# A change to a kernel

A Trainium2 kernel in Tile. Each change is traced through the code before it is run; then its result is given, and at the end why.

## The inputs

From the reference program:

~~~python
D_MODEL = 1024
BATCH = 1
SEQ = 256
DEPTH = 2
N_MIXERS = 4
HEADS_PER_GROUP = 4
GROUP_WIDTH = D_MODEL // N_MIXERS
HD = GROUP_WIDTH // HEADS_PER_GROUP
MIX_WIDTH = N_MIXERS * GROUP_WIDTH
NSA_HEADS = HEADS_PER_GROUP
NSA_CMP_LEN = 32
NSA_CMP_STRIDE = 16
NSA_CMP_HIDDEN = 4 * HD
NSA_SEL_LEN = 64
NSA_TOPK = 16
NSA_WINDOW = 512
DIFF_HEADS = HEADS_PER_GROUP
DIFF_QK_DIM = HD // 2
DIFF_V_DIM = HD
GLA_HEADS = HEADS_PER_GROUP
GLA_DK = HD // 2
GLA_DV = HD
GLA_GATE_RANK = 16
GLA_TAU = 16.0
HG_HEADS = HEADS_PER_GROUP
HG_DK = HD
HG_DV = HD
CHUNK = 64
Q_BLOCK = 128
D_FF = 7 * D_MODEL // 2
N_EXPERTS = 8
TOP_K = 2
D_FF_EXPERT = 7 * D_MODEL // 2
PLE_DIM = 256
EPS = 1e-6
NEG = -1e30
BIG = 1e30
IN_COLS = sum(IN_SPLITS)
kernel_name = 'hybrid_nsa_diff_gla_hgrn2_moe_block'
~~~

The reference program's inputs, by name, type and shape:

~~~text
x: float32 [1, 256, 1024]
p: float32 [2, 1, 256, 256]
norm_attn: float32 [2, 1024]
w_in: float32 [2, 1024, 3228]
w_out: float32 [2, 1024, 1024]
nsa_cmp_pos: float32 [2, 2, 32, 64]
nsa_cmp_w1: float32 [2, 2, 2048, 256]
nsa_cmp_w2: float32 [2, 2, 256, 64]
nsa_qk_gain: float32 [2, 4, 64]
diff_qk_gain: float32 [2, 2, 32]
diff_lambda: float32 [2, 4, 32]
diff_norm: float32 [2, 64]
gla_w_gate2: float32 [2, 16, 128]
gla_b_gate: float32 [2, 128]
gla_norm: float32 [2, 64]
hgrn_lb_logits: float32 [2, 256]
hgrn_norm: float32 [2, 64]
norm_ffn: float32 [2, 1024]
ffn_w_gate: float32 [1, 1024, 3584]
ffn_w_up: float32 [1, 1024, 3584]
ffn_w_down: float32 [1, 3584, 1024]
moe_router: float32 [1, 1024, 8]
moe_w_gate: float32 [1, 8, 1024, 3584]
moe_w_up: float32 [1, 8, 1024, 3584]
moe_w_down: float32 [1, 8, 3584, 1024]
ple_norm: float32 [2, 1024]
ple_w_gate: float32 [2, 1024, 1024]
ple_w_proj: float32 [2, 256, 1024]
~~~

## The kernel

This version passes the check below. Parts that the changes do not touch are left out, as marked.

~~~python
# ... lines 1 to 5 stand in the diff
from concourse import mybir
from concourse._compat import with_exitstack
F32 = mybir.dt.float32
F32R = mybir.dt.float32r
BF16 = mybir.dt.bfloat16
U8 = mybir.dt.uint8
I32 = mybir.dt.int32
# ... lines 13 to 15 left out
AX = mybir.AxisListType
P = 128
D = 1024
NK = D // P
DEPTH = 2
EPS = 1e-6
NEG = -1e30
N_EXP = 8
NB = 7
RAW = 2048
PAR = {}
_o = 0
for _n, _w in (("lam", 128), ("dn", 64), ("gn", 64), ("rn", 64), ("lb", 512), ("cg", 6), ("pos", 32),
               ("w2", 256), ("wg2", 128), ("router", 64)):
    PAR[_n] = slice(_o, _o + _w)
    _o += _w
# ... lines 32 to 65 stand in the diff
    def act_copy(o, i, scale=1.0):
        S.activation(o, i, AF.Copy, scale=scale)
# ... lines 68 to 76 stand in the diff
                plan.extend((A["ffn_gu"][2 * f2], A["ffn_gu"][2 * f2 + 1], A["ffn_dn"][f2]))
        else:
            gu = [(e, b) for e in range(N_EXP) for b in range(NB)]
            for n, (e, b) in enumerate(gu):
                plan.extend(A["moe_gu"][e, b, t] for t in range(4))
                if n:
                    e1, b1 = gu[n - 1]
                    plan.extend(A["moe_dn"][e1, 2 * b1 + t] for t in range(2))
            plan.extend(A["moe_dn"][N_EXP - 1, 2 * (NB - 1) + t] for t in range(2))
# ... lines 86 to 91 left out
    def load_next():
        if at[0] < len(plan):
            src = plan[at[0]]
# ... lines 95 to 99 left out
    def pop():
        while at[0] < min(at[1] + BUFS["raw"] - 1, len(plan)) or at[0] <= at[1]:
            load_next()
        at[1] += 1
        return ring.pop(0)
    def split(x, o_hi, o_lo):
        act_copy(o_hi, x)
        V.tensor_tensor(o_lo, x, f(o_hi), op=ALU.subtract)
    def pop_split():
        r = pop()
        n = r.shape[1]
        hi, lo = T("hi", [P, RAW], F32R)[:, :n], T("lo", [P, RAW], F32R)[:, :n]
        split(r, hi, lo)
        return hi, lo
    def mm3(o, lh, ll, rh, rl, start, stop):
        PE.matmul(o, lh, rh, start=start, stop=False)
        PE.matmul(o, lh, rl, start=False, stop=False)
        PE.matmul(o, ll, rh, start=False, stop=stop)
    def mm(o, l, r, start=True, stop=True):
        PE.matmul(o, l, r, start=start, stop=stop, skip_group_check=True)
    h = sb.tile([P, 2, D], F32, name="h")
    for t in range(2):
        nc.sync.dma_start(h[:, t, :], A["x"][t])
    cf = sb.tile([P, NCF], F32, name="cf")
    nc.sync.dma_start(cf, A["const_f"])
    one = sb.tile([P, 1], F32, name="one")
    V.memset(one, 1.0)
# ... lines 127 to 133 stand in the diff
        V.tensor_scalar(r[:n], ss[:n], EPS, None, op0=ALU.add)
# ... lines 135 to 141 stand in the diff
    def norm(g, cn):
        xh, xl = T("x", [P, NK, 256], F32R), T("x", [P, NK, 256], F32R)
        for t in range(2):
            ss = T("sm", [P, 1])
            S.activation(cn[:, t, :], h[:, t, :], AF.Square, scale=1.0 / 32.0, accum_out=ss)
            rs = rstd(ss, P, 1)
            V.scalar_tensor_tensor(cn[:, t, :], h[:, t, :], rs, g, op0=ALU.mult, op1=ALU.mult)
            transposed(cn, t, xh, xl)
        return xh, xl
    def transposed(x, t, xh, xl):
        for q in range(2):
            pt = PS("c", [P, 4, P])
            for c in range(4):
                transpose(pt[:, c, :], x[:, t, (4 * q + c) * P:(4 * q + c + 1) * P])
# ... lines 156 to 170 stand in the diff
                k = k0 + kk
                mm3(acc[t], xh[:, k, t * P:(t + 1) * P], xl[:, k, t * P:(t + 1) * P],
                    wh[:, kk, n0:n0 + n], wl[:, kk, n0:n0 + n], first and kk == 0, last and kk == nk - 1)
    def full_product(xh, xl):
        acc = [PS("w", [P, 2, 512]) for _ in range(2)]
        for q in range(4):
            wh, wl = pop_split()
            wh = wh.rearrange("p (k n) -> p k n", k=2)
            wl = wl.rearrange("p (k n) -> p k n", k=2)
            order = [(t, kk, n) for t in range(2) for kk in range(2) for n in range(2)]
            for t, kk, n in order:
                k = 2 * q + kk
                mm3(acc[t][:, n, :], xh[:, k, t * P:(t + 1) * P], xl[:, k, t * P:(t + 1) * P],
# ... lines 184 to 190 stand in the diff
        if i == 0:
            late_consts()
# ... lines 193 to 199 stand in the diff
            acc = PS("w", [P, 2, 512])
            for q in range(2):
                wh, wl = pop_split()
                wh = wh.rearrange("p (k n) -> p k n", k=4)
                wl = wl.rearrange("p (k n) -> p k n", k=4)
                tokens_x_w([acc[:, t, :424] for t in range(2)], xh, xl, 4 * q, 4, wh, wl, 0, 424,
                           q == 0, q == 1)
            if g4 == 0:
                act_copy(uA, acc[:, :, :284])
# ... lines 209 to 214 left out
        v_slc, v_win, d_v, g_v, r_i = 0, 64, 128, 384, 640
# ... lines 216 to 235 left out
        S.activation(e1, e1, AF.Exp, scale=-1.0)
        S.activation(e1, e1, AF.Ln, bias=one)
        ls = T("S4", [P, 2, 396])
        V.tensor_scalar(ls, z, 0.0, None, op0=ALU.min)
        V.tensor_tensor(ls, ls, e1, op=ALU.subtract)
        V.tensor_tensor(z[:, :, :256], ls[:, :, :256], z[:, :, :256], op=ALU.subtract)
        kp = T("S2", [P, 2, 256])
# ... lines 243 to 257 left out
        lh, ll = T("S4", [P, 2, 396], F32R), T("S4", [P, 2, 396], F32R)
        split(ls, lh, ll)
        def c_pair():
            wh, wl = pop_split()
            wh = wh.rearrange("p (k n) -> p k n", k=NK)
            wl = wl.rearrange("p (k n) -> p k n", k=NK)
            o = PS("c", [P, 2, 256])
            for c in range(2):
                for k in range(NK):
# ... lines 267 to 323 stand in the diff
        Xc = T("S4", [P, 2, 16, 32])
        G.memset(Xc, 0.0)
        for j in range(2):
            for s in range(2):
                rows = slice(64 * s, 64 * s + 64)
                srcv = bass.AP(tensor=pd.tensor, offset=pd[rows, j, s:s + 1].offset,
                               ap=[pd[rows].ap[0], (2, 16), (16, 15)])
                pos = par[rows, PAR["pos"]][:, j * 16:(j + 1) * 16].unsqueeze(2).to_broadcast([64, 16, 15])
                V.tensor_tensor(Xc[rows, j, :, :15], srcv, pos, op=ALU.add)
# ... lines 333 to 356 left out
        V.tensor_tensor(vbd, pcv[:, 1, :].unsqueeze(1).to_broadcast([P, 4, 64]),
                        cb[:, CB["bd"]].rearrange("p (h d) -> p h d", d=64), op=ALU.mult)
        kc2 = T("S1", [P, 2, 64])
        ssk = T("sm", [P, 1])
        S.activation(kc2[:32, 0, :], pcv[:32, 0, :], AF.Square, scale=0.125, accum_out=ssk[:32])
        rsk = rstd(ssk, 32, 1)
        V.tensor_scalar(kc2[:32], pcv[:32, 0, :].unsqueeze(1).to_broadcast([32, 2, 64]), rsk[:32], None,
                        op0=ALU.mult)
        pkc = PS("c", [P, 32])
# ... lines 366 to 454 stand in the diff
            S.activation(s2, po, AF.Square, scale=0.125)
            ss = T("sm", [P, 4])
            V.tensor_reduce(ss, s2, axis=AX.X, op=ALU.add)
            rs = rstd(ss, P, 4)
            V.tensor_tensor(osl, po, rs.unsqueeze(2).to_broadcast([P, 4, 64]), op=ALU.mult)
            if m == 1:
                V.tensor_tensor(osl, osl, ngain.unsqueeze(1).to_broadcast([P, 4, 64]), op=ALU.mult)
# ... lines 462 to 494 stand in the diff
                for a in range(4):
                    transpose(pt[:, a, :], p[:, a, kb * P:(kb + 1) * P])
                s = T("S2", [P, 4, P])
                if kb == 0:
                    act_copy(s, pt)
# ... lines 500 to 520 stand in the diff
            pt = PS("c", [P, P])
            transpose(pt, p.rearrange("p a b -> p (a b)"))
            pT = T("S1", [P, P])
            V.tensor_copy(pT, pt)
            po = PS("c", [P, 4, 64])
# ... lines 526 to 539 stand in the diff
        le = T("sm", [P, 2])
        V.tensor_reduce(le, lt, axis=AX.X, op=ALU.add)
        S.activation(le, le, AF.Exp)
# ... lines 543 to 563 stand in the diff
        mh, ml = T("x", [P, NK, 256], F32R), T("x", [P, NK, 256], F32R)
        for t in range(2):
            transposed(mix, t, mh, ml)
        acc = full_product(mh, ml)
        for t in range(2):
# ... lines 569 to 574 stand in the diff
        if i == 0:
            ffn(xh, xl)
        else:
            moe(cn, xh, xl, par)
        if tap:
            tap(i, "h2", h)
        pT = T("S2", [P, 2, 256])
        nc.scalar.dma_start(pT, A["p"][i])
        pTh, pTl = T("S2", [P, 2, 256], F32R), T("S2", [P, 2, 256], F32R)
        split(pT, pTh, pTl)
        wh, wl = pop_split()
        wh = wh.rearrange("p (k n) -> p k n", k=2)
        wl = wl.rearrange("p (k n) -> p k n", k=2)
# ... lines 588 to 597 left out
        g_attn = gain_row("norm_attn", i + 1) if i + 1 < DEPTH else None
        acc = full_product(xh, xl)
# ... lines 600 to 609 left out
    def lower_bound(par):
        l0, l1 = par[:, PAR["lb"]][:, :256], par[:, PAR["lb"]][:, 256:]
        m = T("S1", [P, 256])
        V.tensor_tensor(m, l0, l1, op=ALU.max)
        pq = T("S2", [P, 2, 256])
# ... lines 615 to 619 left out
        V.tensor_tensor(pq, pq, m.unsqueeze(1).to_broadcast([P, 2, 256]), op=ALU.mult)
# ... lines 621 to 624 left out
    def ffn(xh, xl):
        acc = [PS("w", [P, 2, 512]) for _ in range(2)]
        pend = []
        def down(f0):
            wh, wl = pop_split()
            wh = wh.rearrange("p (k n) -> p k n", k=2)
            wl = wl.rearrange("p (k n) -> p k n", k=2)
# ... lines 632 to 659 left out
    def moe(cn, xh, xl, par):
        rh, rl = T("sm2", [P, 64], F32R), T("sm2", [P, 64], F32R)
        split(par[:, PAR["router"]], rh, rl)
        pl = PS("c", [P, 2, 8])
# ... lines 664 to 669 left out
        mx = sb.tile([P, 2, 8], F32, name="mx")
# ... lines 671 to 676 left out
        iota8 = cf[:, CF["iota8"]]
# ... lines 678 to 696 left out
        tri, ones = cb[:, CB["tri"]], cb[:, CB["ones"]]
# ... lines 698 to 707 left out
        V.tensor_scalar(over, most, float(P), None, op0=ALU.is_gt)
        ch, cl = T("x", [P, 2, D], F32R), T("x", [P, 2, D], F32R)
        for t in range(2):
            split(cn[:, t, :], ch[:, t, :], cl[:, t, :])
        iota = cf[:, CF["iota"]]
        if stop != "noover":
            spill(ch, cl, pos, comb, over)
        sel, xg = {}, {}
        def gather(pr):
            s = T("S2", [P, 2, 2, P], F32R)
            for t in range(2):
# ... lines 719 to 725 stand in the diff
                    cc = slice((2 * c2 + c) * P, (2 * c2 + c + 1) * P)
# ... lines 727 to 735 stand in the diff
                st = T("S1", [P, 2, P], F32R)
                act_copy(st, o)
# ... lines 738 to 744 stand in the diff
                    wh, wl = pop_split()
                    wh = wh.rearrange("p (k n) -> p k n", k=4)
# ... lines 747 to 753 stand in the diff
            V.tensor_tensor(s, s, o[:, 1, :], op=ALU.mult)
            hid[e, b] = s
        def down(e, b):
            s = hid.pop((e, b))
            pt = PS("c", [P, 4, P])
            for c in range(4):
                transpose(pt[:, c, :], s[:, c * P:(c + 1) * P])
            hh, hl = T("S2", [P, 4, P], F32R), T("S2", [P, 4, P], F32R)
            split(pt, hh, hl)
            if b == 0:
                acc[e] = [PS("c", [P, 512]) for _ in range(2)]
            for q in range(2):
                wh, wl = pop_split()
                wh = wh.rearrange("p (k n) -> p k n", k=2)
                wl = wl.rearrange("p (k n) -> p k n", k=2)
                for kk in range(2):
                    c = 2 * q + kk
                    for n in range(2):
                        mm3(acc[e][n], hh[:, c, :], hl[:, c, :], wh[:, kk, n * 512:(n + 1) * 512],
                            wl[:, kk, n * 512:(n + 1) * 512], b == 0 and c == 0, b == NB - 1 and c == 3)
# ... lines 774 to 788 stand in the diff
        for e in range(N_EXP):
            for b in range(NB):
                if e == 0 and b == 0:
                    gather(0)
                if b == 5 and e % 2 == 1 and e + 1 < N_EXP:
                    gather(e // 2 + 1)
                gate_up(e, b)
                if last is not None:
# ... lines 797 to 799 left out
    def spill(ch, cl, pos, comb, over):
        iota = cf[:, CF["iota"]]
        rv = nc.values_load(over[0:1, 0:1], min_val=0, max_val=1)
        with tc.If(rv > 0):
            pd = dr.tile([N_EXP, P, 4], F32, name="slots")
            pk = sb.tile([P, N_EXP, 4], F32, name="pk")
# ... lines 806 to 809 left out
            with tc.For_i(0, N_EXP, 1) as e:
                pc = T("sm", [P, 1, 4])
                nc.sync.dma_start(pc, pd[bass.ds(e, 1)].rearrange("e p c -> p e c"))
                pc = pc[:, 0, :]
# ... lines 814 to 816 left out
                xg = T("S4", [P, NK, P])
# ... lines 818 to 825 left out
                po = PS("c", [P, 2, P])
# ... lines 827 to 830 left out
                acc = [PS("c", [P, 512]) for _ in range(2)]
# ... lines 832 to 859 left out
                for n in range(2):
                    act_copy(y[:, n * 512:(n + 1) * 512], acc[n])
                for t in range(2):
                    for n in range(2):
                        o = PS("c", [P, 512])
                        mm(o, sT[:, t, :], y[:, n * 512:(n + 1) * 512])
                        hs = h[:, t, n * 512:(n + 1) * 512]
                        V.scalar_tensor_tensor(hs, o, pc[:, 2 + t:3 + t], hs, op0=ALU.mult, op1=ALU.add)
    g = g_next
    for i in range(DEPTH):
# ... lines 870 to 890 stand in the diff
    for g in range(4):
        for n in range(15):
            sel[32 * g + n, 32 * (g // 2) + n] = 1.0
    cf[:, CF["sel"]] = sel
    dup = np.zeros((P, 2, P), np.float32)
    for j in range(2):
        dup[64 * j + r % 64, j, r] = 1.0
    cf[:, CF["dup"]] = dup.reshape(P, -1)
    cf[:, CF["valid"]] = (r >= 31)[:, None]
    cf[:, CF["iota"]] = r[None]
    cf[:, CF["iota8"]] = np.arange(8)[None]
    import ml_dtypes
# ... lines 903 to 921 stand in the diff
            g = tok + i
            mid = g // B * B + B // 2
            lo, up = (mid, g) if g >= mid else (g + 1, mid - 1)
            for s in range(max(lo - tok, 0), min(up - tok, P - 1) + 1):
# ... lines 926 to 932 stand in the diff
            ple_w_gate, ple_w_proj):
    L = DEPTH
    c = np.ascontiguousarray
    o = {"x": c(x.reshape(2, P, D)), "norm_attn": c(norm_attn), "norm_ffn": c(norm_ffn), "ple_norm": c(ple_norm)}
    o["p"] = c(p.reshape(L, 256, 2, P).transpose(0, 3, 2, 1))
    wt = np.zeros((L, D, 1696), w_in.dtype)
# ... lines 939 to 945 left out
    def pairs(w):
# ... lines 947 to 960 left out
    par = np.zeros((L, P, NPAR), x.dtype)
# ... lines 962 to 966 left out
    cg = np.zeros((L, P, 6), x.dtype)
    qg = nsa_qk_gain
# ... lines 969 to 997 left out
~~~

## The check

Each version is built for the chip and then run in the instruction-level simulator with its race detector on. The run must end, and the outputs must be finite and agree with the reference within bounds. A version can fail by a data race, a semaphore race, a deadlock, NaN or inf, wrong values, a read of memory that it has not written, or a refusal by the build. The simulator fills memory that was never written with NaN and refuses most reads of bytes that still belong to an earlier tile. Tile gives a tile its slot at its first write; tiles of one tag take their slots in the order in which the code first writes them, while other ready work may be reordered; a deadlock over slots is found when the kernel is built. The race detector takes semaphore waits and drains, with what follows from them, as order. Queue order serves between TensorE's matmuls and transposes, except in the row-tile case below; on another engine it does not order a compute instruction's write after an earlier compute instruction's read, whatever the distance. It also counts as data races, when nothing orders them, two engines on one PSUM bank and 32-partition quadrant, reads included; two matmuls from different row tiles of one tiling mode into one bank and quadrant; and two Pool instructions in which different Q7 cores both read or both write the same 16 partitions, the cores being counted from each operand's start partition. A wait on an engine's compute instruction covers its earlier compute instructions. Most reads of SBUF or PSUM bytes last written under another tensor's name are refused, padding included.

## Change 1, to the kernel above

~~~diff
--- before.py
+++ after.py
@@ -1,5 +1,5 @@
 import math
-from contextlib import ExitStack
+from contextlib import ExitStack, contextmanager
 import numpy as np
 import concourse.bass as bass
 import concourse.tile as tile
@@ -32,34 +32,50 @@
 NPAR = _o
 CF = {}
 _o = 0
-for _n, _w in (("ident", 128), ("esel", 7 * 22), ("rsel", 7 * 128), ("sel", 64), ("dup", 256),
-               ("valid", 2), ("iota", 128), ("iota8", 8)):
+for _n, _w in (("ident", 128), ("esel", 3 * 10), ("rsel", 3 * 128), ("sel", 64), ("dup", 256), ("hm2", 2),
+               ("hm4", 4), ("hm2m", 2), ("hm4m", 4), ("hm4s", 4), ("valid", 2), ("iota", 128), ("iota8", 8)):
     CF[_n] = slice(_o, _o + _w)
     _o += _w
 NCF = _o
 CB = {}
 _o = 0
-for _n, _w in (("ident", 128), ("causal", 128), ("cmp", 256), ("tri", 128), ("ones", 128), ("bd", 256)):
+for _n, _w in (("ident", 128), ("causal", 128), ("cmp", 64), ("tri", 128), ("ones", 128), ("bd", 256)):
     CB[_n] = slice(_o, _o + _w)
     _o += _w
 NCB = _o
 LEVELS = (256, 128, 64, 32, 16, 8, 4, 2)
-MASKED = ((128, 64, 32), (16,), (8,), (4,), (2,))
 @with_exitstack
 def decoder_trunk(ctx: ExitStack, tc: tile.TileContext, A, out, stop=None, tap=None):
     nc = tc.nc
     sb = ctx.enter_context(tc.tile_pool(name="sb", bufs=1))
     ps = ctx.enter_context(tc.tile_pool(name="ps", bufs=1, space=bass.MemoryType.PSUM))
     dr = ctx.enter_context(tc.tile_pool(name="dr", bufs=1, space=bass.MemoryType.DRAM))
-    BUFS = {"raw": 5, "hi": 2, "lo": 2, "x": 2, "S8": 5, "S4": 5, "S2": 8, "S1": 10, "sm": 24, "sm2": 4,
-            "par": 1, "u2": 1, "w": 2, "c": 4}
-    cnt = [0]
+    BUFS = {"raw": 6, "hi": 2, "lo": 2, "x": 2, "g": 1, "par": 1, "sm": 24, "sm2": 4, "w": 2, "c": 4}
+    MIXER = {"S8": 3, "S4": 8, "S2": 7, "S1": 10}
+    FFN = {"hi+": 1, "lo+": 1, "S8": 2, "S4": 6, "S2": 8, "S1": 6}
+    count = [0]
+    turn = {}
+    phase = {}
+    @contextmanager
+    def phase_pool(name, bufs):
+        with tc.tile_pool(name=name, bufs=1, reuse_waits="tile") as pool:
+            phase.update(pool=pool, bufs=bufs)
+            yield
+            phase.clear()
     def T(tag, shape, dt=F32):
-        cnt[0] += 1
-        return sb.tile(shape, dt, name=f"{tag}_{cnt[0]}", tag=tag, bufs=BUFS[tag])
+        count[0] += 1
+        name = f"{tag}_{count[0]}"
+        if phase and tag + "+" in phase["bufs"]:
+            n = BUFS[tag] + phase["bufs"][tag + "+"]
+            turn[tag] = (turn.get(tag, -1) + 1) % n
+            if turn[tag] >= BUFS[tag]:
+                return phase["pool"].tile(shape, dt, name=name, tag=tag + "+", bufs=n - BUFS[tag])
+        if tag in BUFS:
+            return sb.tile(shape, dt, name=name, tag=tag, bufs=BUFS[tag])
+        return phase["pool"].tile(shape, dt, name=name, tag=tag, bufs=phase["bufs"][tag])
     def PS(tag, shape, dt=F32):
-        cnt[0] += 1
-        return ps.tile(shape, dt, name=f"p{tag}_{cnt[0]}", tag="p" + tag, bufs=BUFS[tag])
+        count[0] += 1
+        return ps.tile(shape, dt, name=f"p{tag}_{count[0]}", tag="p" + tag, bufs=BUFS[tag])
     V, S, G, PE = nc.vector, nc.scalar, nc.gpsimd, nc.tensor
     def f(ap):
         return ap.bitcast(F32)
@@ -68,9 +84,9 @@
     plan = []
     def plan_layer(i):
         plan.extend(A["win_t"][i, t] for t in range(8))
-        plan.extend(A["win_c"][i, t] for t in range(4))
+        plan.extend(A["win_c"][i, t] for t in range(2))
         plan.extend(A["cmp_w1"][i, t] for t in range(4))
-        plan.extend(A["win_c"][i, t] for t in range(4, 6))
+        plan.extend(A["win_c"][i, t] for t in range(2, 6))
         plan.extend(A["w_out"][i, t] for t in range(4))
         if i == 0:
             for f2 in range(14):
@@ -127,7 +143,7 @@
     ident = cf[:, CF["ident"]]
     def transpose(o, i):
         mm(o, i, ident[:i.shape[0], :i.shape[0]])
-    mhalf = sb.tile([P, 4], F32, name="mhalf")
+    mhalf = sb.tile([P, 8], F32, name="mhalf")
     V.memset(mhalf, -0.5)
     def rstd(ss, n, w):
         r = T("sm", [P, w])
@@ -135,7 +151,7 @@
         G.tensor_tensor(r[:n], r[:n], mhalf[:n, :w], op=ALU.pow)
         return r
     def gain_row(name, i):
-        g = T("S4", [P, D])
+        g = T("g", [P, D])
         src = A[name]
         nc.scalar.dma_start(g, bass.AP(tensor=src.tensor, offset=src.offset + i * D, ap=[[0, P], [1, D]]))
         return g
@@ -156,15 +172,15 @@
             split(pt, xh[:, 4 * q:4 * q + 4, t * P:(t + 1) * P], xl[:, 4 * q:4 * q + 4, t * P:(t + 1) * P])
     g_next = gain_row("norm_attn", 0)
     cb = sb.tile([P, NCB], BF16, name="cb")
-    msk = sb.tile([P, len(MASKED), P], U8, name="msk")
+    msk = sb.tile([P, 7, 64], U8, name="msk")
     tcat = sb.tile([P, 9 * P], F32R, name="tcat")
     identb = cb[:, CB["ident"]]
     def late_consts():
         nc.scalar.dma_start(cb, A["const_b"])
-        tf = T("S8", [P, 9 + len(MASKED), P])
+        tf = T("S8", [P, 9 * P + 7 * 64])
         nc.scalar.dma_start(tf, A["const_t"])
-        V.tensor_copy(tcat, tf[:, :9].rearrange("p a b -> p (a b)"))
-        V.tensor_copy(msk, tf[:, 9:])
+        V.tensor_copy(tcat, tf[:, :9 * P])
+        V.tensor_copy(msk.rearrange("p a b -> p (a b)"), tf[:, 9 * P:])
     def tokens_x_w(acc, xh, xl, k0, nk, wh, wl, n0, n, first, last):
         for kk in range(nk):
             for t in range(2):
@@ -184,7 +200,7 @@
                     wh[:, kk, n * 512:(n + 1) * 512], wl[:, kk, n * 512:(n + 1) * 512],
                     k == 0, k == NK - 1)
         return acc
-    def layer(i, g_attn):
+    def mixers(i, g_attn):
         lam_init = 0.8 - 0.6 * math.exp(-0.3 * i)
         par = T("par", [P, NPAR])
         nc.scalar.dma_start(par, A["params"][i])
@@ -193,7 +209,7 @@
         cg = par[:, PAR["cg"]]
         cn = T("S8", [P, 2, D])
         xh, xl = norm(g_attn, cn)
-        uA = T("u2", [P, 2, 284])
+        uA = T("S4", [P, 2, 284])
         Vt = T("S8", [P, 2, 900])
         gt = T("S4", [P, 2, 512])
         for g4 in range(4):
@@ -267,57 +283,45 @@
                     mm3(o[:, c, :], wh[:, k, c * P:(c + 1) * P], wl[:, k, c * P:(c + 1) * P],
                         xh[:, k, :], xl[:, k, :], k == 0, k == NK - 1)
             return o
-        qk = [T("S2", [P, 2, 256]) for _ in range(3)]
         o = c_pair()
-        V.tensor_copy(qk[0][:, 0, :], o[:, 0, :])
-        V.tensor_scalar(qk[0][:, 1, :], o[:, 1, :], 32.0 ** -0.5, None, op0=ALU.mult)
-        o = c_pair()
-        for c in range(2):
-            act_copy(qk[1 + c][:, 1, :], o[:, c, :])
-        pk = PS("c", [P, 2, 256])
-        for c in range(2):
-            for t in range(2):
-                transpose(pk[:, c, t * P:(t + 1) * P], kp[:, t, c * P:(c + 1) * P])
-        for c in range(2):
-            act_copy(qk[1 + c][:, 0, :], pk[:, c, :])
-        X = []
-        for c in range(3):
-            src = slice(268, 396) if c == 0 else slice((c - 1) * P, c * P)
-            E = T("S8", [P, 8, 256])
-            for t in range(2):
-                pe_ = PS("w", [P, 8, P])
-                for n in range(2):
-                    r = tcat[:, (t + 4 * n) * P:(t + 4 * n + 4) * P]
-                    mm(pe_[:, 4 * n:4 * n + 4, :], lh[:, t, src], r, True, False)
-                    mm(pe_[:, 4 * n:4 * n + 4, :], ll[:, t, src], r, False, True)
-                sc = 1.0 / 16.0 if c == 0 else 1.0
-                if t == 0:
-                    S.activation(E[:, :, :P], pe_, AF.Exp, scale=sc)
-                else:
-                    S.activation(E[:, 1:, P:], pe_[:, :7, :], AF.Exp, scale=sc)
-                    S.activation(E[:, 0, P:], pe_[:, 7, :], AF.Exp, scale=sc)
-            for n, B in enumerate(LEVELS):
-                w = B // 2
-                src = qk[c]
-                a = bass.AP(tensor=src.tensor, offset=src.offset,
-                            ap=[src.ap[0], (B, 256 // B), (256 + w, 2), (1, w)])
-                ev = E[:, n, :].rearrange("p (b s r) -> p b s r", s=2, r=w)
-                V.tensor_tensor(ev, ev, a, op=ALU.mult)
-            X.append(E)
-        nr = T("S8", [P, 7, 256])
-        pst = PS("c", [22, 256])
-        def take(o, c, n, col):
-            sq = T("S1", [P, 256])
-            S.activation(sq, o[:, c, :], AF.Square)
-            mm(pst, cf[:, CF["esel"]][:, n * 22:(n + 1) * 22], sq, n == 0, n == 6)
-            V.tensor_scalar(nr[:, n, :], o[:, c, :], cg[:, col:col + 1], None, op0=ALU.mult)
-        o = c_pair()
-        take(o, 0, 0, 0)
-        take(o, 1, 1, 0)
-        o = c_pair()
-        take(o, 0, 2, 1)
+        pst = PS("c", [10, 256])
+        esel = cf[:, CF["esel"]]
+        kn = T("S1", [P, 256])
+        V.tensor_scalar(kn, o[:, 0, :], cg[:, 1:2], None, op0=ALU.mult)
+        sq = T("S1", [P, 256])
+        S.activation(sq, o[:, 0, :], AF.Square)
+        mm(pst, esel[:, :10], sq, True, False)
         kv = T("S1", [P, 256])
         V.tensor_copy(kv, o[:, 1, :])
+        o = c_pair()
+        dk = T("S2", [P, 2, 256])
+        V.tensor_scalar(dk, o, cg[:, 4:5], None, op0=ALU.mult)
+        sq = T("S2", [P, 2, 256])
+        S.activation(sq, o, AF.Square)
+        for c in range(2):
+            mm(pst, esel[:, 10 * c + 10:10 * c + 20], sq[:, c, :], False, c == 1)
+        var = T("S1", [10, 256])
+        V.tensor_scalar(var, pst, EPS, None, op0=ALU.add)
+        rst = T("S1", [10, 256])
+        S.activation(rst, var, AF.Ln)
+        S.activation(rst, rst, AF.Exp, scale=-0.5)
+        tmp = T("S1", [10, 256])
+        V.scalar_tensor_tensor(tmp, rst, -0.5, var, op0=ALU.mult, op1=ALU.mult)
+        V.tensor_tensor(tmp, tmp, rst, op=ALU.mult)
+        V.scalar_tensor_tensor(rst, tmp, 1.5, rst, op0=ALU.add, op1=ALU.mult)
+        rsel = cf[:10, CF["rsel"]]
+        pr = PS("c", [P, 256])
+        mm(pr, rsel[:, :P], rst)
+        V.tensor_tensor(kn, kn, pr, op=ALU.mult)
+        pr = PS("c", [P, 2, 256])
+        for c in range(2):
+            mm(pr[:, c, :], rsel[:, (c + 1) * P:(c + 2) * P], rst)
+        V.tensor_tensor(dk, dk, pr, op=ALU.mult)
+        pdk = PS("c", [P, 2, 256])
+        for j in range(2):
+            mm(pdk[:, j, :], cf[:, CF["dup"]][:, j * P:(j + 1) * P], kn)
+        kd = T("S2", [P, 2, 256])
+        V.tensor_copy(kd, pdk)
         pd = PS("c", [P, 2, 256])
         for j in range(2):
             mm(pd[:, j, :], cf[:, CF["dup"]][:, j * P:(j + 1) * P], kv)
@@ -366,89 +370,33 @@
         transpose(pkc, kc2[:32].rearrange("p a b -> p (a b)"))
         kcT = T("sm2", [P, 32])
         S.activation(kcT, pkc, AF.Copy, scale=cg[:, 2:3])
-        for n, (c0, col) in enumerate(((3, 3), (5, 4))):
+        hm2, hm4 = cf[:, CF["hm2"]], cf[:, CF["hm4"]]
+        mgn, mgd = T("sm", [P, 2]), T("sm", [P, 4])
+        V.tensor_scalar(mgn, hm2, cg[:, 0:1], None, op0=ALU.mult)
+        V.tensor_scalar(mgd, hm4, cg[:, 3:4], None, op0=ALU.mult)
+        def spread(dst, src, m, n):
+            V.tensor_tensor(dst, src.unsqueeze(1).to_broadcast([P, n, 256]),
+                            m.unsqueeze(2).to_broadcast([P, n, 256]), op=ALU.mult)
+        def queries(n, m, hm, scale, q):
             o = c_pair()
-            take(o, 0, c0, col)
-            take(o, 1, c0 + 1, col)
-        var = T("S1", [22, 256])
-        V.tensor_scalar(var, pst, EPS, None, op0=ALU.add)
-        rst = T("S1", [22, 256])
-        S.activation(rst, var, AF.Ln)
-        S.activation(rst, rst, AF.Exp, scale=-0.5)
-        tmp = T("S1", [22, 256])
-        V.scalar_tensor_tensor(tmp, rst, -0.5, var, op0=ALU.mult, op1=ALU.mult)
-        V.tensor_tensor(tmp, tmp, rst, op=ALU.mult)
-        V.scalar_tensor_tensor(rst, tmp, 1.5, rst, op0=ALU.add, op1=ALU.mult)
-        for c0 in (0, 2, 4, 6):
-            n = min(2, 7 - c0)
-            pr = PS("c", [P, 2, 256])
-            for c in range(n):
-                mm(pr[:, c, :], cf[:22, CF["rsel"]][:, (c0 + c) * P:(c0 + c + 1) * P], rst)
-            V.tensor_tensor(nr[:, c0:c0 + n, :], nr[:, c0:c0 + n, :], pr[:, :n, :], op=ALU.mult)
-        if tap:
-            tap(i, "nr", nr)
-            tap(i, "V", Vt)
-        pdk = PS("c", [P, 2, 256])
-        for j in range(2):
-            mm(pdk[:, j, :], cf[:, CF["dup"]][:, j * P:(j + 1) * P], nr[:, 2, :])
-        kd = T("S2", [P, 2, 256])
-        V.tensor_copy(kd, pdk)
-        mix = T("hi", [P, 2, D])
-        def linear(gi, pairs, vcol):
-            A_T = []
-            for heads in pairs:
-                def levels(pl, n, t, s):
-                    tk = slice(t * P, (t + 1) * P)
-                    for hh, (c, r0, K) in enumerate(heads):
-                        if n is None:
-                            mm(pl[:, hh, s, :], qk[c][r0:r0 + K, 0, tk], qk[c][r0:r0 + K, 1, tk])
-                        else:
-                            e = X[c][r0:r0 + K, n, tk]
-                            mm(pl[:, hh, s, :], e, e)
-                def take_level(o, pl, n, s):
-                    if n is None:
-                        V.tensor_tensor(o, pl[:, :, s, :], ident.unsqueeze(1).to_broadcast([P, 2, P]), op=ALU.mult)
-                    else:
-                        V.copy_predicated(o, msk[:, n - 3, :].unsqueeze(1).to_broadcast([P, 2, P]), pl[:, :, s, :])
-                at_ = [T("S1", [P, 2, P]) for _ in range(3)]
-                fine = (None, 7, 6, 5)
-                for t in range(2):
-                    pl = PS("w", [P, 2, 4, P])
-                    for s, n in enumerate(fine):
-                        levels(pl, n, t, s)
-                    for s, n in enumerate(fine):
-                        take_level(at_[t], pl, n, s)
-                pl = PS("w", [P, 2, 4, P])
-                for t in range(2):
-                    levels(pl, 4, t, 2 * t)
-                    levels(pl, 3, t, 2 * t + 1)
-                    for n in (2, 1):
-                        B = LEVELS[n]
-                        w = B // 2
-                        for b in range(P // B):
-                            j0, i0 = t * P + b * B, t * P + b * B + w
-                            for hh, (c, r0, K) in enumerate(heads):
-                                e = X[c][r0:r0 + K, n]
-                                mm(pl[b * B:b * B + w, hh, 2 * t + 1, b * B + w:(b + 1) * B], e[:, j0:j0 + w],
-                                   e[:, i0:i0 + w])
-                for t in range(2):
-                    take_level(at_[t], pl, 4, 2 * t)
-                    take_level(at_[t], pl, 3, 2 * t + 1)
-                pl = PS("w", [P, 2, 4, P])
-                for hh, (c, r0, K) in enumerate(heads):
-                    e = X[c][r0:r0 + K, 0]
-                    mm(pl[:, hh, 0, :], e[:, :P], e[:, P:])
-                act_copy(at_[2], pl[:, :, 0, :])
-                A_T.append(at_)
+            sq = T("S2", [P, 2, 256])
+            S.activation(sq, o, AF.Square)
+            for c in range(2):
+                spread(q[:, c * n:(c + 1) * n, :], o[:, c, :], m, n)
+            pq = PS("c", [P, 2, 2 * n])
             for t in range(2):
-                po = PS("c", [P, 4, 64])
-                for a in range(4):
-                    at_ = A_T[a // 2]
-                    vs = slice(vcol + a * 64, vcol + a * 64 + 64)
-                    if t:
-                        mm(po[:, a, :], at_[2][:, a % 2, :], Vt[:, 0, vs], True, False)
-                    mm(po[:, a, :], at_[t][:, a % 2, :], Vt[:, t, vs], t == 0, True)
-                finish(2 + gi, t, po)
+                for c in range(2):
+                    mm(pq[:, t, c * n:(c + 1) * n], sq[:, c, t * P:(t + 1) * P], hm)
+            r = T("sm", [P, 2, 8])[:, :, :2 * n]
+            V.tensor_scalar(r, pq, EPS, None, op0=ALU.add)
+            G.tensor_tensor(r, r, mhalf[:, :2 * n].unsqueeze(1).to_broadcast([P, 2, 2 * n]), op=ALU.pow)
+            V.tensor_scalar(r, r, scale, None, op0=ALU.mult)
+            return r
+        qn = T("S4", [P, 4, 256])
+        rn = queries(2, mgn, cf[:, CF["hm2m"]], 64.0 ** -0.5, qn)
+        dq = T("S8", [P, 8, 256])
+        rd = queries(4, mgd, cf[:, CF["hm4m"]], 32.0 ** -0.5, dq)
+        mix = T("S8", [P, 2, D])
         def finish(m, t, po):
             osl = mix[:, t, m * 256:(m + 1) * 256].rearrange("p (h d) -> p h d", d=64)
             s2 = T("S1", [P, 4, 64])
@@ -462,33 +410,27 @@
             else:
                 V.tensor_tensor(osl, osl, gt[:, t, (m - 2) * 256:(m - 1) * 256].rearrange("p (h d) -> p h d", d=64),
                                 op=ALU.mult)
-        linear(0, [[(0, 32 * a, 32) for a in (2 * b, 2 * b + 1)] for b in range(2)], g_v)
-        linear(1, [[(1 + b, 64 * a, 64) for a in range(2)] for b in range(2)], r_i)
-        def scores(t, pairs):
+        def scores(t, qs, ka):
             nk = (t + 1) * P
-            o = PS("w", [P, 2, 2, 256])
-            for a in range(2):
-                for b in range(2):
-                    qa, ka = pairs[a][b]
-                    mm(o[:, a, b, :nk], qa[:, t * P:(t + 1) * P], ka[:, :nk], True, False)
-                    mm(o[:, a, b, t * P:nk], identb, cb[:, CB["causal"]], False, True)
-            return o[:, :, :, :nk]
-        def softmax(o, scale):
-            nk = o.shape[3]
-            mx = T("sm", [P, 2, 2])
-            V.tensor_reduce(mx, o.rearrange("p a b n -> p b a n"), axis=AX.X, op=ALU.max)
-            V.tensor_scalar(mx, mx, -scale, None, op0=ALU.mult)
-            p = T("S4" if nk > P else "S2", [P, 2, 2, nk])
-            sm = T("sm", [P, 2, 2])
-            for b in range(2):
-                for a in range(2):
-                    S.activation(p[:, b, a, :], o[:, a, b, :], AF.Exp, bias=mx[:, b, a:a + 1], scale=scale,
-                                 accum_out=sm[:, b, a:a + 1])
-            r = T("sm", [P, 2, 2])
+            o = PS("w" if t else "c", [P, 4, nk])
+            for a in range(4):
+                mm(o[:, a, :], qs[:, a, t * P:(t + 1) * P], ka[:, :nk], True, False)
+                mm(o[:, a, t * P:], identb, cb[:, CB["causal"]], False, True)
+            return o
+        def softmax(o, sc):
+            nk = o.shape[2]
+            mx = T("sm", [P, 4])
+            V.tensor_reduce(mx, o, axis=AX.X, op=ALU.max)
+            V.scalar_tensor_tensor(mx, mx, -1.0, sc, op0=ALU.mult, op1=ALU.mult)
+            p = T("S4" if nk > P else "S2", [P, 4, nk])
+            sm = T("sm", [P, 4])
+            for a in range(4):
+                S.activation(p[:, a, :], o[:, a, :], AF.Exp, bias=mx[:, a:a + 1], scale=sc[:, a:a + 1],
+                             accum_out=sm[:, a:a + 1])
+            r = T("sm", [P, 4])
             V.reciprocal(r, sm)
             return p, r
         def weighted(t, p, vof):
-            po = PS("c", [P, 4, 64])
             pts = []
             for kb in range(t + 1):
                 pt = PS("c", [P, 4, P])
@@ -500,21 +442,18 @@
                 else:
                     V.tensor_copy(s, pt)
                 pts.append(s)
+            po = PS("c", [P, 4, 64])
             for a in range(4):
                 for kb in range(t + 1):
                     mm(po[:, a, :], pts[kb][:, a, :], vof(a, kb), kb == 0, kb == t)
             return po
-        sc = 64.0 ** -0.5
-        qh = [nr[64 * (a % 2):64 * (a % 2) + 64, a // 2, :] for a in range(4)]
-        for t in range(2):
+        def nsa(t):
             osl = mix[:, t, 0:256].rearrange("p (h d) -> p h d", d=64)
-            pc = PS("w", [P, 2, 2, 256])
-            for a in range(2):
-                for b in range(2):
-                    mm(pc[:, a, b, :32], qh[2 * b + a][:, t * P:(t + 1) * P], kcT[64 * a:64 * a + 64, :], True, False)
-                    mm(pc[:, a, b, :32], identb, cb[:, CB["cmp"]][:, t * P:t * P + 32], False, True)
-            p, r = softmax(pc[:, :, :, :32], sc)
-            p, r = p.rearrange("p b a n -> p (b a) n"), r.rearrange("p b a -> p (b a)")
+            pc = PS("c", [P, 4, 32])
+            for a in range(4):
+                mm(pc[:, a, :], qn[:, a, t * P:(t + 1) * P], kcT, True, False)
+                mm(pc[:, a, :], identb, cb[:, CB["cmp"]][:, t * 32:(t + 1) * 32], False, True)
+            p, r = softmax(pc, rn[:, t, :])
             V.tensor_tensor(r, r, nsg[:, t, :, 0], op=ALU.mult)
             if t == 0:
                 V.tensor_scalar(r, r, cf[:, CF["valid"]][:, 0:1], None, op0=ALU.mult)
@@ -526,14 +465,23 @@
             mm(po, pT, vbd)
             V.tensor_tensor(osl, po, r.unsqueeze(2).to_broadcast([P, 4, 64]), op=ALU.mult)
             for br, vc in ((0, v_slc), (1, v_win)):
-                o = scores(t, [[(qh[2 * b + a], kd[64 * a:64 * a + 64, br, :]) for b in range(2)] for a in range(2)])
-                p, r = softmax(o, sc)
-                p, r = p.rearrange("p b a n -> p (b a) n"), r.rearrange("p b a -> p (b a)")
+                p, r = softmax(scores(t, qn, kd[:, br, :]), rn[:, t, :])
                 V.tensor_tensor(r, r, nsg[:, t, :, 1 + br], op=ALU.mult)
                 po = weighted(t, p, lambda a, kb: Vt[:, kb, vc:vc + 64])
                 tm = T("S1", [P, 4, 64])
                 V.tensor_tensor(tm, po, r.unsqueeze(2).to_broadcast([P, 4, 64]), op=ALU.mult)
                 V.tensor_tensor(osl, osl, tm, op=ALU.add)
+        def differential(t):
+            nk = (t + 1) * P
+            W = T("S4" if t else "S2", [P, 4, nk])
+            for c in range(2):
+                p, r = softmax(scores(t, dq[:, 4 * c:4 * c + 4, :], dk[:, c, :]), rd[:, t, 4 * c:4 * c + 4])
+                for a in range(2):
+                    r1 = r[:, 2 * a + 1:2 * a + 2]
+                    V.tensor_scalar(p[:, 2 * a + 1, :], p[:, 2 * a + 1, :], r1, lc, op0=ALU.mult, op1=ALU.mult)
+                    V.scalar_tensor_tensor(W[:, 2 * c + a, :], p[:, 2 * a, :], r[:, 2 * a:2 * a + 1],
+                                           p[:, 2 * a + 1, :], op0=ALU.mult, op1=ALU.subtract)
+            finish(1, t, weighted(t, W, lambda a, kb: Vt[:, kb, d_v + a * 64:d_v + a * 64 + 64]))
         lt = T("S1", [P, 2, 32])
         lam = par[:, PAR["lam"]].rearrange("p (a b d) -> p a b d", a=2, b=2)
         V.tensor_tensor(lt, lam[:, :, 0, :], lam[:, :, 1, :], op=ALU.mult)
@@ -543,21 +491,104 @@
         lc = T("sm", [P, 1])
         V.tensor_tensor(lc, le[:, 0:1], le[:, 1:2], op=ALU.subtract)
         V.tensor_scalar(lc, lc, lam_init, None, op0=ALU.add)
-        sc = 32.0 ** -0.5
-        for t in range(2):
-            nk = (t + 1) * P
-            W = T("S4" if t else "S2", [P, 4, nk])
-            for hd in range(2):
-                rows = [slice(64 * hd + 32 * a, 64 * hd + 32 * a + 32) for a in range(2)]
-                o = scores(t, [[(nr[r_, 3 + b, :], nr[r_, 5 + b, :]) for b in range(2)] for r_ in rows])
-                p, r = softmax(o, sc)
-                V.tensor_scalar(r[:, :, 1], r[:, :, 1], lc, None, op0=ALU.mult)
-                for b in range(2):
-                    V.tensor_scalar(p[:, b, 1, :], p[:, b, 1, :], r[:, b, 1:2], None, op0=ALU.mult)
-                    V.scalar_tensor_tensor(W[:, 2 * b + hd, :], p[:, b, 0, :], r[:, b, 0:1], p[:, b, 1, :],
-                                           op0=ALU.mult, op1=ALU.subtract)
-            po = weighted(t, W, lambda a, kb: Vt[:, kb, d_v + a * 64:d_v + a * 64 + 64])
-            finish(1, t, po)
+        nsa(0)
+        o = c_pair()
+        kg = T("S1", [P, 1, 256])
+        V.tensor_copy(kg[:, 0, :], o[:, 0, :])
+        qg = T("S4", [P, 4, 256])
+        spread(qg, o[:, 1, :], cf[:, CF["hm4s"]], 4)
+        self_g = T("S1", [P, 256])
+        V.scalar_tensor_tensor(self_g, o[:, 1, :], 32.0 ** -0.5, kg[:, 0, :], op0=ALU.mult, op1=ALU.mult)
+        pk = PS("c", [P, 2, 256])
+        for c in range(2):
+            for t in range(2):
+                transpose(pk[:, c, t * P:(t + 1) * P], kp[:, t, c * P:(c + 1) * P])
+        kr = T("S2", [P, 2, 256])
+        act_copy(kr, pk)
+        o = c_pair()
+        qr = T("S4", [P, 4, 256])
+        for c in range(2):
+            spread(qr[:, 2 * c:2 * c + 2, :], o[:, c, :], hm2, 2)
+        self_r = T("S2", [P, 2, 256])
+        V.tensor_tensor(self_r, o, kr, op=ALU.mult)
+        pd0 = PS("c", [P, 2, 8])
+        for t in range(2):
+            tk = slice(t * P, (t + 1) * P)
+            mm(pd0[:, t, :4], self_g[:, tk], hm4)
+            for c in range(2):
+                mm(pd0[:, t, 4 + 2 * c:6 + 2 * c], self_r[:, c, tk], hm2)
+        d0 = T("sm", [P, 2, 8])
+        V.tensor_copy(d0, pd0)
+        def halves(ap, B):
+            return ap.rearrange("p (b s r) -> p b s r", s=2, r=B // 2)
+        def decays(c):
+            src = slice(268, 396) if c == 0 else slice((c - 1) * P, c * P)
+            E = T("hi", [P, 8, 256])
+            for t in range(2):
+                pe_ = PS("w", [P, 8, P])
+                for n in range(2):
+                    r = tcat[:, (t + 4 * n) * P:(t + 4 * n + 4) * P]
+                    mm(pe_[:, 4 * n:4 * n + 4, :], lh[:, t, src], r, True, False)
+                    mm(pe_[:, 4 * n:4 * n + 4, :], ll[:, t, src], r, False, True)
+                sc = 1.0 / 16.0 if c == 0 else 1.0
+                if t == 0:
+                    S.activation(E[:, :, :P], pe_, AF.Exp, scale=sc)
+                else:
+                    S.activation(E[:, 1:, P:], pe_[:, :7, :], AF.Exp, scale=sc)
+                    S.activation(E[:, 0, P:], pe_[:, 7, :], AF.Exp, scale=sc)
+            kk = kg[:, 0, :] if c == 0 else kr[:, c - 1, :]
+            for n, B in enumerate(LEVELS):
+                lo = halves(E[:, n, :], B)[:, :, 0, :]
+                G.tensor_tensor(lo, lo, halves(kk, B)[:, :, 0, :], op=ALU.mult)
+            return E
+        def head_pair(E, q, d):
+            Z = T("lo", [P, 2, 8, P])
+            for n, B in enumerate(LEVELS):
+                up = halves(E[:, n, :], B)[:, :, 1, :]
+                for a in range(2):
+                    V.tensor_tensor(Z[:, a, n, :].rearrange("p (b r) -> p b r", r=B // 2), up,
+                                    halves(q[:, a, :], B)[:, :, 1, :], op=ALU.mult)
+            at_ = [T("S1", [P, 2, P]) for _ in range(3)]
+            for t in range(2):
+                pl = PS("w", [P, 8, 2, 64])
+                for n in range(1, 8):
+                    mm(pl[:, n, :, :], E[:, n, t * P:(t + 1) * P], Z[:, :, n, t * 64:(t + 1) * 64])
+                V.tensor_tensor(at_[t], ident.unsqueeze(1).to_broadcast([P, 2, P]),
+                                d[:, t, :].unsqueeze(2).to_broadcast([P, 2, P]), op=ALU.mult)
+                for n in range(7, 0, -1):
+                    B = LEVELS[n]
+                    r = B // 2
+                    nb = P // B
+                    for a in range(2):
+                        V.copy_predicated(halves(at_[t][:, a, :], B)[:, :, 1, :],
+                                          msk[:, n - 1, :].rearrange("p (b r) -> p b r", r=r),
+                                          pl[:, n, a, :].rearrange("p (b r) -> p b r", r=r))
+            po = PS("c", [P, 2, P])
+            mm(po, E[:, 0, :P], Z[:, :, 0, :])
+            act_copy(at_[2], po)
+            return at_
+        def linear_out(m, at4, vcol):
+            for t in range(2):
+                po = PS("c", [P, 4, 64])
+                for a in range(4):
+                    at_ = at4[a // 2]
+                    vs = slice(vcol + a * 64, vcol + a * 64 + 64)
+                    if t:
+                        mm(po[:, a, :], at_[2][:, a % 2, :], Vt[:, 0, vs], True, False)
+                    mm(po[:, a, :], at_[t][:, a % 2, :], Vt[:, t, vs], t == 0, True)
+                finish(m, t, po)
+        E = decays(0)
+        nsa(1)
+        a0 = head_pair(E, qg[:, 0:2, :], d0[:, :, 0:2])
+        a1 = head_pair(E, qg[:, 2:4, :], d0[:, :, 2:4])
+        E = decays(1)
+        differential(0)
+        linear_out(2, (a0, a1), g_v)
+        a0 = head_pair(E, qr[:, 0:2, :], d0[:, :, 4:6])
+        E = decays(2)
+        differential(1)
+        a1 = head_pair(E, qr[:, 2:4, :], d0[:, :, 6:8])
+        linear_out(3, (a0, a1), r_i)
         if tap:
             tap(i, "mix", mix)
         g_ffn = gain_row("norm_ffn", i)
@@ -569,6 +600,13 @@
             V.tensor_tensor(h[:, t, :], h[:, t, :], acc[t].rearrange("p a b -> p (a b)"), op=ALU.add)
         if tap:
             tap(i, "h1", h)
+        return par, g_ffn
+    def layer(i, g_attn):
+        with phase_pool(f"mixers{i}", MIXER):
+            par, g_ffn = mixers(i, g_attn)
+        with phase_pool(f"ffn{i}", FFN):
+            return feed_forward(i, par, g_ffn)
+    def feed_forward(i, par, g_ffn):
         cn = T("S8", [P, 2, D])
         xh, xl = norm(g_ffn, cn)
         g_ple = gain_row("ple_norm", i)
@@ -719,7 +757,8 @@
                 V.tensor_tensor(s[:, t], iota.unsqueeze(1).to_broadcast([P, 2, P]),
                                 pos[:, t, 2 * pr:2 * pr + 2].unsqueeze(2).to_broadcast([P, 2, P]),
                                 op=ALU.is_equal)
-            gh, gl = T("S8", [P, NK, 2, P], F32R), T("S8", [P, NK, 2, P], F32R)
+            gh = [T("S4", [P, NK, P], F32R) for _ in range(2)]
+            gl = [T("S4", [P, NK, P], F32R) for _ in range(2)]
             for c2 in range(4):
                 o = PS("c", [P, 2, 2, P])
                 for c in range(2):
@@ -727,9 +766,10 @@
                     for t in range(2):
                         mm(o[:, c], ch[:, t, cc], s[:, t], t == 0, False)
                         mm(o[:, c], cl[:, t, cc], s[:, t], False, t == 1)
-                split(o, gh[:, 2 * c2:2 * c2 + 2], gl[:, 2 * c2:2 * c2 + 2])
-            xg[pr] = (gh, gl)
+                for j in range(2):
+                    split(o[:, :, j, :], gh[j][:, 2 * c2:2 * c2 + 2], gl[j][:, 2 * c2:2 * c2 + 2])
             for j in range(2):
+                xg[2 * pr + j] = (gh[j], gl[j])
                 o = PS("c", [P, 2, P])
                 for t in range(2):
                     transpose(o[:, t, :], f(s[:, t, j, :]))
@@ -738,7 +778,7 @@
                 sel[2 * pr + j] = st
         hid, acc = {}, {}
         def gate_up(e, b):
-            gh, gl = xg[e // 2]
+            gh, gl = xg[e]
             o = PS("w", [P, 2, 512])
             for g in range(2):
                 for q in range(2):
@@ -747,7 +787,7 @@
                     wl = wl.rearrange("p (k n) -> p k n", k=4)
                     for kk in range(4):
                         k = 4 * q + kk
-                        mm3(o[:, g, :], gh[:, k, e % 2, :], gl[:, k, e % 2, :], wh[:, kk, :], wl[:, kk, :],
+                        mm3(o[:, g, :], gh[:, k, :], gl[:, k, :], wh[:, kk, :], wl[:, kk, :],
                             k == 0, k == NK - 1)
             s = T("S2", [P, 512])
             S.activation(s, o[:, 0, :], AF.Silu)
@@ -774,15 +814,14 @@
             if b == NB - 1:
                 scatter(e)
         def scatter(e):
-            y = T("S8", [P, 2, D], F32R)
+            st = sel.pop(e)
             for n in range(2):
-                split(acc[e][n], y[:, 0, n * 512:(n + 1) * 512], y[:, 1, n * 512:(n + 1) * 512])
-            st = sel.pop(e)
-            for t in range(2):
-                for n in range(2):
+                yh, yl = T("S2", [P, 512], F32R), T("S2", [P, 512], F32R)
+                split(acc[e][n], yh, yl)
+                for t in range(2):
                     o = PS("c", [P, 512])
-                    mm(o, st[:, t, :], y[:, 0, n * 512:(n + 1) * 512], True, False)
-                    mm(o, st[:, t, :], y[:, 1, n * 512:(n + 1) * 512], False, True)
+                    mm(o, st[:, t, :], yh, True, False)
+                    mm(o, st[:, t, :], yl, False, True)
                     hs = h[:, t, n * 512:(n + 1) * 512]
                     V.scalar_tensor_tensor(hs, o, comb[:, t, e:e + 1], hs, op0=ALU.mult, op1=ALU.add)
         last = None
@@ -870,21 +909,23 @@
         g = layer(i, g)
 T_COLS = ((2460, 2716), (640, 652), (1932, 1948), (1948, 2204), (2972, 3228), (448, 512), (576, 640),
           (1164, 1420), (1676, 1932), (2716, 2972))
-C_COLS = ((1548, 1676), (1420, 1548), (2204, 2460), (0, 256), (384, 448), (512, 576), (256, 320), (320, 384),
-          (652, 908), (908, 1164))
+C_COLS = ((384, 448), (512, 576), (256, 320), (320, 384), (908, 1164), (0, 256), (652, 908), (1548, 1676),
+          (1420, 1548), (2204, 2460))
 def _constants():
     r = np.arange(P)
     cf = np.zeros((P, NCF), np.float32)
     cf[:, CF["ident"]] = np.eye(P)
-    esel = np.zeros((P, 7, 22), np.float32)
-    rsel = np.zeros((P, 7, P), np.float32)
+    esel = np.zeros((P, 3, 10), np.float32)
+    rsel = np.zeros((P, 3, P), np.float32)
     row = 0
-    for c in range(7):
-        w = 64 if c < 3 else 32
+    for c, w in enumerate((64, 32, 32)):
         for b in range(P // w):
             esel[b * w:(b + 1) * w, c, row] = 1.0 / w
             rsel[row, c, b * w:(b + 1) * w] = 1.0
             row += 1
+    hm2, hm4 = np.eye(2).repeat(64, 0), np.eye(4).repeat(32, 0)
+    cf[:, CF["hm2"]], cf[:, CF["hm4"]] = hm2, hm4
+    cf[:, CF["hm2m"]], cf[:, CF["hm4m"]], cf[:, CF["hm4s"]] = hm2 / 64.0, hm4 / 32.0, hm4 * 32.0 ** -0.5
     cf[:, CF["esel"]] = esel.reshape(P, -1)
     cf[:, CF["rsel"]] = rsel.reshape(P, -1)
     sel = np.zeros((P, 64), np.float32)
@@ -903,19 +944,18 @@
     cb = np.zeros((P, NCB), np.float32)
     cb[:, CB["ident"]] = np.eye(P)
     cb[:, CB["causal"]] = np.where(r[None] <= r[:, None], 0.0, NEG)
-    ok = np.zeros((2, P, 4, 32), bool)
+    ok = np.zeros((P, 2, 32), bool)
     for t in range(2):
         for n in range(15):
-            ok[t, :, :, n] = (16 * n + 31 <= t * P + r)[:, None]
-    cb[:, CB["cmp"]] = np.where(ok, 0.0, NEG).transpose(1, 0, 2, 3).reshape(P, 256)
+            ok[:, t, n] = 16 * n + 31 <= t * P + r
+    cb[:, CB["cmp"]] = np.where(ok, 0.0, NEG).reshape(P, 64)
     cb[:, CB["tri"]] = r[:, None] < r[None]
     cb[:, CB["ones"]] = 1.0
     cb[:, CB["bd"]] = np.repeat(np.eye(4), 32, 0).repeat(64, 1)
-    m = np.zeros((P, len(MASKED), P), bool)
-    j, i = r[:, None], r[None]
-    for n, sizes in enumerate(MASKED):
-        for B in sizes:
-            m[:, n] |= (j // B == i // B) & (j % B < B // 2) & (i % B >= B // 2)
+    m = np.zeros((P, 7, 64), np.float32)
+    for n, B in enumerate(LEVELS[1:]):
+        i = r[r % B >= B // 2]
+        m[:, n] = (r[:, None] // B == i[None] // B) & (r[:, None] % B < B // 2)
     def seg(B, tok):
         t = np.zeros((P, P), np.float32)
         for i in range(P):
@@ -926,7 +966,7 @@
                 t[s, i] = 1.0
         return t
     tc_ = np.stack([seg(256, 0)] + [seg(B, 0) for B in LEVELS[1:]] + [seg(256, P)], 1)
-    return cf, cb.astype(ml_dtypes.bfloat16), np.concatenate([tc_, m], 1).astype(np.float32)
+    return cf, cb.astype(ml_dtypes.bfloat16), np.concatenate([tc_.reshape(P, -1), m.reshape(P, -1)], 1)
 def _layout(x, p, norm_attn, w_in, w_out, nsa_cmp_pos, nsa_cmp_w1, nsa_cmp_w2, nsa_qk_gain, diff_qk_gain,
             diff_lambda, diff_norm, gla_w_gate2, gla_b_gate, gla_norm, hgrn_lb_logits, hgrn_norm, norm_ffn,
             ffn_w_gate, ffn_w_up, ffn_w_down, moe_router, moe_w_gate, moe_w_up, moe_w_down, ple_norm,
~~~

### Trace

1. Hunks in order.
- Import of `contextmanager`, used by `phase_pool`.
- `CF`/`CB` resized; `MASKED` gone.
- Pools: "raw" 6 slots, new "g" (1 slot), phase pools `MIXER` and `FFN`; S8/S4/S2/S1 move there, and "hi+"/"lo+" add a third slot in FFN.
- `plan_layer`: `win_c` becomes two tiles, `cmp_w1` four, `win_c` four.
- `mhalf` is 8 wide; `gain_row` uses "g"; `msk` becomes [P,7,64]; `tf` has 1600 columns.
- Projection section: `kn`, `dk`, `kv`, a `pst` of 10 rows.
- `queries`, `spread`; `mix` in S8.
- `scores`, `softmax`, `weighted`, `nsa`, `differential` rewritten.
- `decays`, `head_pair`, `linear_out` replace `linear`.
- MoE: S4 gather tiles per expert, S2 scatter tiles.
- Host constants and `C_COLS` reordered.

2. SBUF space. NCF = 128+30+384+64+256+2+4+2+4+4+2+128+8 = 1016, so 4064 B. NCB = 832, so 1664 B. NPAR = 1318, so 5272 B. Permanent: raw 49152, hi 16384, lo 16384, x 16384, g 4096, par 5272, sm 24×96 = 2304, sm2 1024, h 8192, cf 4064, cb 1664, msk 448, tcat 4608, one and mhalf 36: 130012 B. MIXER: 24576+32768+14336+10240 = 81920. Sum 211932. The Trainium skill gives about 208 KiB usable, about 212,800 B, so about 900 B remain for `mx`, `pk` and a few unprinted small tiles. FFN: 8192×2+16384+24576+16384+6144 = 79872, less than MIXER. The printed lines fit; some risk stays.

3. PSUM. "w" is 2 slots of 2 banks, "c" 4 slots of 1: 8 banks. `pl` [P,8,2,64] is 4096 B, two banks. `pc`, `pq`, `pd0`, and `scores` at t=0 ([P,4,128] = 2048 B) fit one bank.

4. Weight order. `c_pair` pops `win_c` 0 (kn, kv) and 1 (dk), the compression follows, then 2 (nsa q), 3 (diff q), 4 (GLA k, q), 5 (HGRN q). `C_COLS`: (384,448),(512,576) into chunk 0 and (256,320),(320,384) into chunk 1; (908,1164); (0,256); (652,908); (1548,1676),(1420,1548); (2204,2460). This matches each use, including `kg` from `o[:, 0, :]` and `qg` from `o[:, 1, :]`. Gain columns 1, 4, 0, 3 agree with the removed `take` calls.

5. `pst`: three matmuls, start only on the first and stop on the last, K=128, all into the same [10,256]. `esel` rows 0-1, 2-5, 6-9 match the three chunks; `rsel` is read on rows :10 with `rst` [10,256]. All ten rows are written before `var` reads.

6. Slots in MIXER. S8: `tf`, `cn`, `Vt`, `dq`, `mix`. `tf` and `cn` end before `dq` and `mix`; three stay live, three exist. S4 during `nsa(1)`: gt, lh, ll, qn, qg, qr and one `p` make 7 of 8; in `differential(1)`: gt, lh, ll, qr, W, one or two `p`. S2: kp lives until the transposes after `nsa(0)`, with dk and kd, leaving four for `p` and `s`; later dk, kr, W, p, s. S1: a0 and a1 take 6, s2 one, of 10. "hi": E0, E1, E2 on two slots; E2 needs E0, whose last readers, the GLA `head_pair` calls, stand earlier. Z's four tiles on "lo" rotate likewise. Where could a later reader hold an earlier slot? The printed lines show none.

7. "g" has one slot. `g_next` is read in the mixer norm, `g_ffn` written after it, `g_ple` after `norm(g_ffn, cn)`. Does `g_attn` come before the last read of `g_ple`? That read lies in lines left out; no verdict can rest on it. `moe` reuses "x" for `ch, cl`, so the `xh, xl` given to `full_product` must be made anew in lines 588-597, the natural place for a norm with `g_ple`.

8. `decays`/`head_pair`. E [P,8,256] and Z [P,2,8,128] are 8192 B, the "hi"/"lo" size. Pool multiplies the lower half of each block by k, SBUF only, all from partition 0. Z at level B has 256/B blocks of B/2 = 128 values: full. For B=128, t=0 takes Z 0..63, tokens 64..127; t=1 takes 64..127, tokens 192..255. For B=2, t=1 takes positions 64..127, tokens 129, 131 and so on. `pl[:, n]` holds j × (head, 64 upper tokens). Mask, output and data are all [P, 128/B, B/2]. Unwritten `pl[:, 0]` is never read, as n runs 1..7. `at_` is first filled with `ident * d`, then overwritten on disjoint positions. E's upper columns contribute finite values that the mask discards. Level 0 goes through `po`, full 128×128.

9. Diagonal: `self_g` carries 32^-0.5, `hm4` sums 32 rows; `d0` columns 0:4 GLA, 4:8 HGRN, matching the slices. `qg` carries the scale through `hm4s`.

10. Scores. `qn` zeroes the other head's rows, so `kd` and `kcT`, duplicated over both halves, give one head's product. Each start/accumulate pair closes before the next `a` starts in the bank, so cleared bits harm no open group. The rms factor `rn` is positive, so max then scale is sound.

11. Fully masked rows: t=0, r<31 see -1e30 in every `pc` column. Formerly the scale was 0.125 and exact; now `sc` is arbitrary. Does `in*sc + bias` still vanish? `mx` holds round(1e30·sc). With a separately rounded product the difference is 0 and exp gives 1; `valid` then zeroes the row. The Trainium skill describes one fused rounding on the chip, which would leave a residue near 1e21, whose exp is inf or 0, hence NaN. The check runs in the simulator, and whether it fuses is not shown by any printed line. This stays the sharpest numerical risk.

12. `differential`: heads 4c..4c+3 with `rd[:, t, 4c:4c+4]`, odd ones times `r1` and `lc`, both fp32 [P,1]; `lc` exists before the calls. `W[:, 2*c + a]` keeps the old head order.

13. MoE. At e=1, b=5, `gather(1)` takes four S4 tiles while expert 1's two remain and expert 0's two are done: 2+4 = 6, the size of the tag. The first writes need only reads already issued. S1: up to 3 `st`, of 6. `scatter` holds two `acc` plus `o` in "c"; st, yh and yl are all F32R.

14. Removed code: its ordering came from Tile's dependencies, which Tile generates anew for the new tiles. The old row-sliced K=32/64 matmuls disappear, which removes row tiles rather than adding them.

15. Weighing: no certain fault. Ranked risks are NaN in fully masked rows (step 11), a slot cycle in "g" (step 7), and space (step 2). The riskiest new access is the masked `copy_predicated` from `pl`, closed by the matmul loop `for n in range(1, 8)` and the `ident` fill. A pass is forecast.

Verdict before the run: it passes the check (chance of passing: 71 in 100).

### Result

The version produced NaN or inf.

~~~text
NonfiniteError: dt.float32@pc_122_800_set:[[128, 128], [1, 32]]_acted has 512 nonfinite elements, 12.5%
~~~

## Trying a fix

Step 11 found this. The message's `pc` slice of 32 columns is one head's activation: 512 of 4096 elements is likely 16 whole rows, those of the 31 fully masked ones whose fused residue is positive. Unmasking these rows, which `valid` discards anyway, leaves ordinary scores to normalise.

~~~diff
--- before.py
+++ after.py
@@ -949,4 +949,5 @@
         for n in range(15):
             ok[:, t, n] = 16 * n + 31 <= t * P + r
+    ok[:31, 0] = True
     cb[:, CB["cmp"]] = np.where(ok, 0.0, NEG).reshape(P, 64)
     cb[:, CB["tri"]] = r[:, None] < r[None]
~~~

Rows 0 to 30 at t=0 now hold ordinary finite scores, so exp stays near or below 1, the sum is positive and `valid` still zeroes their output. Row 31 onward and t=1 keep their masks, and each has an allowed column; causal rows have their diagonal. No tile, slot or instruction is added. The build already passed, so what remains is a fault that the run shows, such as a wrong value, a refused read or a race, in later code such as the linear mixers or MoE, hidden until now. Chance of passing: 83 in 100.

The patched version passed the check.

The run confirms that the masked rows of `pc` were the fault and that no fault hidden behind it fails the check; the patched version was not run on a chip. The patch cures it: rows 0 to 30 at t=0 keep real scores, and the line adds no ordering and gives up no part of the change. The printed causal mask needs no such line, since it always allows the diagonal.

## Why change 1 failed

The rule is exact cancellation: with one rounding, NEG·sc + `mx` vanishes only if the product that `mx` holds was exact. Otherwise its rounding error remains, up to about 5e21 for sc near 0.1.

The passing kernel masked the same rows but used `sc = 64.0 ** -0.5`, 0.125, a power of two, so the residue was 0.

A chip is harmed too: the Trainium skill (ScalarE: Activation LUTs) records the affine as one fused multiply-add, measured on trn2.

The trace in hindsight. Step 11 found the rows, the operands and the residue, then left the case open as a risk: "The check runs in the simulator, and whether it fuses is not shown by any printed line." The same step had cited the single rounding on the chip. With that rule the printed code decides the case: `sc` comes from `rn`, a per-row `pow` result times 0.125, so NEG·sc is generally inexact over 31 rows and four heads.

`valid` would not have saved it: it scales `r`, while `p` already holds inf, and zero times inf is NaN.

Step 10's "so max then scale is sound" holds for the order of maximum and scaling, but does not cover the rounding inside the activation in fully masked rows. Step 15's "no certain fault" and the forecast of a pass should have yielded to step 11.

Steps 2 and 7 named only risks, a tight space total and the "g" slot; the patched version leaves both untouched and passed, so neither was a fault.

To carry over. When a softmax scale that is not a power of two, such as a per-row one, is applied inside the activation, check rows in which every column is masked with a huge finite NEG: NEG·scale + bias then cancels only if the product is exact, since the ScalarE affine rounds once.
